# A change to a kernel

A Trainium2 kernel in raw Bass. Each change is traced through the code before it is run; then its result is given, and at the end why.

## The inputs

From the reference program:

~~~python
D_MODEL = 1024
BATCH = 1
SEQ = 256
DEPTH = 2
N_META = 16
N_MIXERS = 2
RMS_EPS = 1e-6
MLA_HEADS = 8
QK_NOPE = 128
QK_ROPE = 64
V_HEAD = 128
Q_LORA = 384
KV_LORA = 256
MLA_WIDTH = MLA_HEADS * V_HEAD
ROPE_BASE = 10000.0
Q_BLOCK = 128
MASK_VALUE = -1e30
LRU_WIDTH = 1024
LRU_BLOCKS = 4
LRU_BLOCK = LRU_WIDTH // LRU_BLOCKS
CONV_WIDTH = 4
LRU_C = 8.0
N_HEADS = 8
HEAD_DIM = 128
N_KV_HEADS = 2
ROPE_FRACTION_DIV = 4
ROPE_THETA = 500000.0
IDX_HEADS = 8
IDX_DIM = 64
TOPK_MAX = 256
CONF_WIDTH = D_MODEL
CONF_KERNEL = 31
SC_WIDTH = D_MODEL
SC_KERNEL = 3
FFN_DIM = 2816
FFN_KERNEL = 3
N_BRANCH = 3
NORM_EPS = 1e-6
Q_COLS = N_HEADS * HEAD_DIM
KV_COLS = N_KV_HEADS * HEAD_DIM
IQ_COLS = IDX_HEADS * IDX_DIM
IK_COLS = IDX_DIM
IW_COLS = IDX_HEADS
A_COLS = 2 * CONF_WIDTH
C_COLS = 3 * SC_WIDTH
G_COLS = N_BRANCH * D_MODEL
_IN_SIZES = (Q_COLS, KV_COLS, KV_COLS, IQ_COLS, IK_COLS, IW_COLS, A_COLS, C_COLS, G_COLS)
N_IN = sum(_IN_SIZES)
DEPTH_3 = 1
RET_HEADS = 4
def setup_inputs(seed=0):
    out = dict(first_inputs(seed))
    for name, value in second_inputs(seed + 1).items():
        if name != "x":
            out[name + "_2"] = value
    for name, value in third_inputs(seed + 2).items():
        if name != "x":
            out[name + "_3"] = value
    return out
def setup_inputs(seed=0):
    import zlib
    import numpy as np
    out = dict(_drawn_inputs(seed))
    spreads = {}
    factors = {'a_norm_g': 6.054,
     'a_q_norm_g': 8.0,
     'a_kv_norm_g': 8.0,
     'b_norm_g': 4.168,
     'b_b_rg': 8.0,
     'b_b_ig': 7.77,
     'q_norm_g_2': 5.581,
     'k_norm_g_2': 5.243,
     'conf_conv_b_2': 4.467,
     'conf_ln_b_2': 8.0,
     'ffn_conv_b_2': 4.617,
     'norm1_w_3': 6.365,
     'q_norm_w_3': 8.0,
     'k_norm_w_3': 8.0,
     'norm2_w_3': 5.666}
    for name, (base, spread) in spreads.items():
        noise = np.random.default_rng([zlib.crc32(name.encode()), seed]).standard_normal(out[name].shape)
        drawn = base * np.exp(spread * noise) if base else spread * noise
        out[name] = __import__('jax').numpy.asarray(drawn.astype(out[name].dtype))
    for name, factor in factors.items():
        out[name] = (out[name] * factor).astype(out[name].dtype)
    return out
~~~

## The kernel

This version passes the check below. Parts that the changes do not touch are left out, as marked.

~~~python
from collections import defaultdict
from contextlib import ExitStack, contextmanager
import numpy as np
import concourse.bass as bass
from concourse import mybir
F32 = mybir.dt.float32
ACT = mybir.ActivationFunctionType
ALU = mybir.AluOpType
AX = mybir.AxisListType
P = 128
D = 1024
ND = D // P
S = 256
META = 16
TA = S + META
NEG = -1e30
# ... lines 17 to 22 left out
CK = 31
# ... lines 24 to 38 left out
    def add(stage, weight, layer=0, **kw):
        out.append((stage, weight, layer, kw))
    def pl(stage, weight, layer, its, per, nk, cols_of, part=None):
        add(stage, weight, layer, its=its, n=per, size=nk * len(cols_of(0, 0)),
            part=part or (lambda w, it, q: columns(w, cols_of(it, q))))
# ... lines 44 to 46 left out
        add(stage, weight, layer, its=its, n=per, size=2048, part=lambda w, it, q: evens(w, col(it, q)))
# ... lines 48 to 64 left out
        part=lambda w, it, q: np.concatenate([np.concatenate(
            [v[2 * q + c].reshape(2, P, 256).transpose(1, 0, 2) for v in w], 2) for c in range(2)], 1))
# ... lines 67 to 106 left out
        part=lambda w, it, q: columns(w[q], span(0)))
    add("C.up", "w_ffn_gate_3+w_ffn_up_3", 0, its=10, n=2, size=2048,
        part=lambda w, it, q: evens(w[q], 256 * it + 256))
# ... lines 110 to 144 left out
    at = 0
# ... lines 146 to 150 left out
def pack_params(inputs):
    cols = []
    for name, n in SPEC:
# ... lines 154 to 163 left out
        else:
            k, c = v.shape
            cols.append(v.reshape(k, c // P, P).transpose(2, 1, 0).reshape(P, -1))
        assert cols[-1].shape[1] == n, name
# ... lines 168 to 171 left out
def rope_table(T, dim, rot, base, reps):
    half = rot // 2
    pos = np.arange(T, dtype=np.float32)
    inv = np.power(np.float32(base), -np.arange(0, rot, 2, dtype=np.float32) / np.float32(rot)).astype(np.float32)
    ang = (pos[:, None] * inv[None, :]).T
    c, s = np.ones((dim, T), np.float32), np.zeros((dim, T), np.float32)
    c[:half] = c[half:rot] = np.cos(ang)
    s[:half], s[half:rot] = -np.sin(ang), np.sin(ang)
    swap = np.zeros((dim, dim), np.float32)
    for i in range(half):
        swap[i, i + half] = swap[i + half, i] = 1
    for i in range(rot, dim):
        swap[i, i] = 1
    return np.tile(c, (reps, 1)), np.tile(s, (reps, 1)), np.kron(np.eye(reps, dtype=np.float32), swap)
CONST = {}
def constants():
    parts, at = [], 0
    def add(name, a):
        nonlocal at
        a = np.asarray(a, np.float32).reshape(P, -1)
        CONST[name] = (at, a.shape[1])
        at += a.shape[1]
        parts.append(a)
    add("ident", np.eye(P))
    add("ones", np.ones((P, P)))
    one, at_row = np.zeros((2, P, 32)), np.arange(P)
    one[0, :, 16], one[1, at_row, 16 + at_row // 64] = 1, 1
    add("pick", one[0])
    add("pick64", one[1])
    add("dup", np.concatenate([np.kron(np.ones((1, 2)), np.eye(64))] * 2, 0))
    for name, args in (("mla", (TA, ROPE, ROPE, 10000.0, 2)), ("attn", (S, 128, 32, 500000.0, 1)),
                       ("idx", (S, 64, 16, 500000.0, 2)), ("ret", (S, 128, 128, 10000.0, 1))):
# ... lines 204 to 210 stand in the diff
    causal = np.where(k <= q, 0.0, NEG)
    add("mask0", causal[0:128, 0:128])
    add("mask1", causal[128:256, 0:256])
    add("mask2", causal[256:384, 0:TA])
    lg = np.log1p(-np.exp2(-5.0 - np.arange(4, dtype=np.float32)))
# ... lines 216 to 233 left out
class Engine:
# ... lines 235 to 238 left out
    def value(self, sem, n, back=0):
        if self.loop is None:
            return n
        per = self.counts.turns.get((self.name, self.loop[0]), {}).get(sem, 0)
        return n if per == 0 else self.loop[1] * per + n
    def done(self, sem, event=None):
        self.count[sem] += 1
        if event is not None:
            turns = self.loop[2] if self.loop else 1
            per = self.counts.turns.get((self.name, self.loop[0]), {}).get(sem, 0) if self.loop else 0
            self.counts.events[event] = (sem, self.count[sem], per, turns, self.loop[0] if self.loop else None)
        return self.sems[sem], 1
    def step(self, event=None):
        return self.done(self.name + "_step", event)
    def at(self, event):
        sem, n, per, turns, loop = self.counts.event(event)
        if self.loop and loop == self.loop[0]:
            return self.sems[sem], (n if per == 0 else self.loop[1] * per + n)
        return self.sems[sem], n + per * (turns - 1)
    def at_turn(self, event, turn):
        sem, n, per, turns, loop = self.counts.event(event)
        return self.sems[sem], n + per * turn
    def at_turn_before(self, event):
        sem, n, per, turns, loop = self.counts.event(event)
        assert n > per or not self.counts.known, event
        return self.sems[sem], (self.loop[1] * per + (n - per) if per else n)
    def last(self, before=0):
        sem = self.name + "_step"
        return self.sems[sem], self.value(sem, self.count[sem] - before)
# ... lines 268 to 280 left out
    def frees(self, key, event=None):
# ... lines 282 to 285 left out
class Tensor(Engine):
# ... lines 287 to 290 left out
    def take(self, kind, key):
        b = self.turn[kind] % 4 + (4 if kind == "side" else 0)
        self.turn[kind] += 1
        what = f"use{b}"
        before = self.value(what, self.count[what])
        self.count[what] += 1
        turns = self.loop[2] if self.loop else 1
        per = self.counts.turns.get((self.name, self.loop[0]), {}).get(what, 0) if self.loop else 0
        self.counts.banks[key] = (b, self.count[what], per, turns, self.loop[0] if self.loop else None)
        self.before = before
        return b
    def emptied(self, key):
        return self.sems[f"bank_free{self.counts.banks[key][0]}"], self.before
    def side_done(self, key):
        return self.done("side_done", ("pe", key))
# ... lines 306 to 312 left out
def write_program(nc, wstream, params, consts, tokens, out, counts):
# ... lines 314 to 316 left out
    with ExitStack() as ctx:
        def sb(name, shape):
            return ctx.enter_context(nc.sbuf_tensor(name, shape, F32))
        def sem(name):
            return ctx.enter_context(nc.semaphore(name))
        ring = sb("ring", [P, 2, SLOT])
        cst = sb("cst", [P, CONSTANTS.shape[1]])
# ... lines 324 to 327 left out
        sq = sb("sq", [P, 10, TA])
# ... lines 329 to 333 left out
        zero = sb("zero", [P, 4])
# ... lines 335 to 337 left out
        at = [0]
# ... lines 339 to 343 left out
        psum = [ctx.enter_context(nc.psum_tensor(f"bank{b}", [P, 512], F32)) for b in range(8)]
        def C(name, rows=slice(0, P)):
            a, n = CONST[name]
            return cst[rows, a:a + n]
        def G(name, j):
            return par[:, bass.ds(PARAMS[name] + j, 1)]
        names = ["act_step", "dve_step", "pool_step", "main_done", "side_done",
# ... lines 351 to 356 stand in the diff
        FIRST = 2 * P
        gate, th = area(8, TA), area(8, TA)
        up = area(8, TA + 3)
        in_b = at[0]
        lat, latn = area(5, TA), area(5, TA)
        kr0, kr = area(1, TA), area(2, TA)
# ... lines 363 to 368 left out
        at[0] = in_b
        uc, tr, ti, aa, ty, hs, yb = (area(8, TA) for _ in range(7))
        xg_b = hs
        at[0] = 0
        cp, ac = area(8, S + CK - 1), area(8, S)
        sg = area(24, S)
        qk0, qk = area(10, S), area(10, S)
        v2 = area(2, 2 * P)
        iq0, iq, ik0, ik = area(4, S), area(4, S), area(1, S), area(1, S)
# ... lines 378 to 384 left out
        sel = area(2, S)
# ... lines 386 to 388 left out
        xg_l, xg_f = ya, qk0[:, 0:ND, :]
# ... lines 390 to 393 left out
        sum_ya_l, sum_mg_l = sums_of(arena[:, 0:16 * P]), sums_of(flat(qk)[:, 0:16 * P])
        mixed = {"h_res": flat(h_res[:, :, :])[:, 0:SLOT], "ya": flat(ya), "mg": flat(mg),
                 "iq": arena[:, 8 * (2 * S + CK - 1) + 24 * S + 20 * S + 4 * P:][:, 0:SLOT]}
        sum_down_l = sums_of(arena[:, 8 * (2 * S + CK - 1) + 24 * S:][:, 0:44 * P])
        at[0] = 0
# ... lines 399 to 420 left out
        for L in ("L0", "L1"):
            sums_at.update({(L, "x"): sum_x_l, (L, "ya"): sum_ya_l, (L, "mg"): sum_mg_l, (L, "up"): sum_up_l})
        for r, ks in enumerate(DOWN_PAIRS):
            for L, where in (("L0", sum_down_l), ("L1", sum_down_l), ("C", sum_down_c)):
# ... lines 425 to 433 left out
        def home_of(block):
# ... lines 435 to 437 left out
            return "c" if block[0] == "C" else {"a": "ya", "attn": "iq", "o": "iq", "up": "mg", "down": "mg"}[block[1]]
# ... lines 439 to 447 left out
        LN_G, LN_B = "conf_ln_g_2", "conf_ln_b_2"
        def inverse(key, T=S):
            return tmp[:, {"NKV": 0, "NQ": 2, "N3": 2}.get(key, 1), 0:T]
        def causal_heads(e, pe, mm, L, heads, q, k, v, block_of, beside=None, pair=False, ends=True):
            pr = probs3 if L == "C." else probs
# ... lines 453 to 459 stand in the diff
                mm(b, slice(0, P), slice(0, P), q(h)[:, 0:P], k(h)[:, 0:P])
                mm(b, slice(0, P), slice(P, P + S), q(h)[:, P:S], k(h)).then_inc(*e.side_done((L + "s", h)))
            def turned(h):
                pe.wait_ge(*e.at((L + "p", h)))
                b = e.take("side", (L + "pt", h))
                pe.wait_ge(*e.emptied((L + "pt", h)))
                for c in range(3):
                    ins = mm(b, slice(0, P), slice(P * c, P * c + P), pr[:, h % 2, P * c:P * c + P], C("ident"),
                             transpose=True)
                ins.then_inc(*e.side_done((L + "pt", h)))
            def output(h):
                rows = slice(0, P)
                pe.wait_ge(*e.at((L + "pts", h)))
                for event in ([(("C", "mv", 1, 0), part) for part in ("c11", "c12", "c22")] if pair else [(L + "v2",)]):
                    pe.wait_ge(*e.at(event))
                b = e.take("side", (L + "o", h))
                pe.wait_ge(*e.emptied((L + "o", h)))
                mm(b, rows, slice(0, S), v(h, 0), pts[:, h % 2, 0:S], True, False)
                mm(b, rows, slice(P, S), v(h, 1), pts[:, h % 2, S:S + P],
                   False, True).then_inc(*e.side_done((L + "o", h)))
            for h in range(heads + 1):
                if h < heads:
                    logits(h)
                    block_of(h)
                    turned(h)
                    if beside:
                        beside(h)
                if 1 <= h < heads or h >= 1 and ends:
                    output(h - 1)
            return output
# ... lines 490 to 536 left out
        def _(pe):
            e = Tensor("pe", pe, sems, counts)
            def mm(b, rows, cols, lhs, rhs, start=True, stop=True, transpose=False):
                o = psum[b][rows, cols]
                if transpose:
                    return pe.transpose(o, lhs, rhs)
                return pe.matmul(o, lhs, rhs, start=start, stop=stop, skip_group_check=True)
            def halves(stage, q, nk, widths, rhs, T, first=True, last=True, held=None, ready=None,
# ... lines 545 to 547 left out
                total = sum(widths)
# ... lines 549 to 551 left out
                def multiply(t, off, ks):
                    for k in ks:
                        if ready and k not in seen:
                            turn = isinstance(ready[k][0], tuple)
                            pe.wait_ge(*(e.at_turn(*ready[k]) if turn else e.at(ready[k])))
# ... lines 557 to 569 left out
                for part, (ks, meanwhile) in enumerate(split):
                    for t, width in enumerate(widths):
                        if first and part == 0:
                            banks.append(e.take("main", (stage, q, t)))
                            pe.wait_ge(*e.emptied((stage, q, t)))
# ... lines 575 to 593 left out
            def fast_block(block, key, plain, sums, first=True, last=True, held=None, ready=None, token_major=False):
# ... lines 595 to 598 left out
                def claim(half):
                    if first:
                        banks[half] = e.take("main", (key, half))
                        pe.wait_ge(*e.emptied((key, half)))
                def product(half, col, weight, act, opens=False):
                    for k in range(n):
                        one, two = (act(k), weight[:, k, :]) if token_major else (weight[:, k, :], act(k))
                        ins = mm(banks[half], slice(0, P), slice(P * col, P * col + P), one, two,
# ... lines 607 to 638 left out
            def turned_out(g, events):
# ... lines 640 to 642 left out
                for j in range(2):
                    pe.wait_ge(*e.at(("C", "x", events[j % len(events)])))
                    for t in range(2):
                        ins = mm(b, slice(0, P), slice(S * t + P * j, S * t + P * j + P), x_res[:, 2 * g + j, P * t:P * t + P],
# ... lines 647 to 659 left out
            def total(key, T, terms):
                b = e.take("side", (key, "sum"))
                pe.wait_ge(*e.emptied((key, "sum")))
                for n, (event, square) in enumerate(terms):
                    pe.wait_ge(*e.at(event))
                    ins = mm(b, slice(0, P), slice(0, T), C("ones"), square, n == 0, n == len(terms) - 1)
# ... lines 666 to 677 left out
            def row_sums(key, n, weights, per):
                b = e.take("side", (key, "sum"))
                pe.wait_ge(*e.emptied((key, "sum")))
                for j in range(n):
                    window = CONST[weights][0] + 16 - per * j
                    ins = mm(b, slice(0, 16), slice(0, S), cst[:, window:window + 16], sq[:, j, 0:S],
                             j == 0, j == n - 1)
                ins.then_inc(*e.side_done((key, "sum")))
            def row_spread(key, pairs, per):
                i0 = CONST["ident"][0]
                pe.wait_ge(*e.at((key, "inv")))
                for p in range(pairs):
                    b = e.take("side", (key, "spread", p))
                    pe.wait_ge(*e.emptied((key, "spread", p)))
                    for c in range(2):
                        for r in range(per):
                            row, n = i0 + per * (2 * p + c) + r, P // per
                            ins = mm(b, slice(n * r, n * r + n), slice(S * c, S * c + S),
                                     cst[:, row:row + 1].broadcast_to([P, n]), tmp[:, 0, 0:S])
                    ins.then_inc(*e.side_done((key, "spread", p)))
            def centre_sums(key, n, of, needs):
                for event in needs:
                    pe.wait_ge(*e.at(event))
                b = e.take("side", (key, "mean"))
                pe.wait_ge(*e.emptied((key, "mean")))
                for j in range(n):
                    ins = mm(b, slice(0, P), slice(0, S), C("ones"), of(j), j == 0, j == n - 1)
                ins.then_inc(*e.side_done((key, "mean")))
            def square_sums(key, n, first=0):
                b = e.take("side", (key, "var"))
                pe.wait_ge(*e.emptied((key, "var")))
                for j in range(n):
                    pe.wait_ge(*e.at((key, "sq", j)))
                    ins = mm(b, slice(0, P), slice(0, S), C("ones"), sq[:, first + j, 0:S], j == 0, j == n - 1)
                ins.then_inc(*e.side_done((key, "var")))
            def swapped(key, p, swap, src):
                b = e.take("side", (key, p))
                pe.wait_ge(*e.emptied((key, p)))
                for c in range(2):
                    ins = mm(b, slice(0, P), slice(S * c, S * c + S), C(swap), src[:, 2 * p + c, :])
                ins.then_inc(*e.side_done((key, p)))
# ... lines 719 to 735 left out
            pe.wait_ge(*e.emptied(("kr", 0)))
            mm(b, slice(0, P), slice(0, TA), C("dup", slice(0, ROPE)), kr0[0:ROPE, 0, :]).then_inc(*e.side_done(("kr", 0)))
            b = e.take("side", ("kr", 1))
            pe.wait_ge(*e.emptied(("kr", 1)))
            mm(b, slice(0, P), slice(0, TA), C("mla.dupswap", slice(0, ROPE)), kr0[0:ROPE, 0, :]).then_inc(*e.side_done(("kr", 1)))
# ... lines 741 to 743 left out
            for j in range(4):
                pe.wait_ge(*e.at(("qr0", 3)))
                b = e.take("side", ("qr", j))
                pe.wait_ge(*e.emptied(("qr", j)))
                mm(b, slice(0, P), slice(0, TA), C("mla.swap"), qr0[:, j, :]).then_inc(*e.side_done(("qr", j)))
            def heads_of(buf, j, q0):
                return buf[:, j:j + 2, :].rearrange("p n t -> p (n t)")[:, q0:q0 + P]
            def scores1(h):
# ... lines 752 to 754 left out
                for key, tiles in ((("s", h, 0), ((0, 0), (2, P))), (("s", h, 1), ((1, 0),))):
                    b = e.take("side", key)
                    pe.wait_ge(*e.emptied(key))
                    for t, c0 in tiles:
                        q0, nq, nk = QT[t]
                        mm(b, slice(0, P), slice(c0, c0 + nk), heads_of(qn, h, q0), kn[:, h, 0:nk], True, False)
                        ins = mm(b, slice(0, P), slice(c0, c0 + nk), heads_of(qr, h // 2, q0), kr[:, h % 2, 0:nk],
                                 False, True)
                    ins.then_inc(*e.side_done(key))
            def turned1(h):
# ... lines 765 to 767 left out
                pe.wait_ge(*e.emptied(("pt", h)))
# ... lines 769 to 775 left out
                mm(b, slice(0, P), slice(416, 432), prob1[:, 3 * (h % 2) + 2, 2 * P:2 * P + P], few).then_inc(*e.side_done(("pt", h)))
            def output1(h):
# ... lines 778 to 782 left out
                pe.wait_ge(*e.emptied(("o", h)))
# ... lines 784 to 787 left out
                mm(b, slice(0, P), slice(2 * P, TA), v(2), pt[:, 416:432], False, True).then_inc(*e.side_done(("o", h)))
# ... lines 789 to 791 left out
            for g in range(2):
# ... lines 793 to 795 left out
                for t, (q0, nq, _) in enumerate(QT):
                    b = e.take("main", ("A.v", g, t))
                    pe.wait_ge(*e.emptied(("A.v", g, t)))
                    for k in range(2):
                        ins = mm(b, slice(0, nq), slice(0, 512), latn[:, 3 + k, q0:q0 + nq],
                                 w[:, k, 512 * g:512 * g + 512], k == 0, k == 1)
                    ins.then_inc(*e.done(f"slot_done{slot}" if (g, t) == (1, 2) else "main_done", ("pe", ("A.v", g, t))))
            pe.wait_ge(*e.at(("prob1", "zero")))
# ... lines 804 to 819 left out
            for i in range(2):
# ... lines 821 to 823 left out
                for q in range(2):
                    for t in range(4):
                        key = ("B.rg", i, q, t)
                        b = e.take("main", key)
                        pe.wait_ge(*e.emptied(key))
                        for k in range(2):
                            ins = mm(b, slice(0, P), slice(0, TA), w[:, q, k, P * t:P * t + P], uc[:, 4 * i + 2 * q + k, :],
                                     k == 0, k == 1)
                        ins.then_inc(*e.done(f"slot_done{slot}" if (q, t) == (1, 3) else "main_done", ("pe", key)))
# ... lines 833 to 836 left out
            for l in range(2):
                L = f"L{l}."
                unscaled(L + "a0", ["N3", "L0.n1"] if l == 0 else [L + "n1"], xg_l, S)
# ... lines 840 to 843 left out
                blocks(L + "iq", 8, x256, S)
                halves(L + "ik", 0, 8, [72], x256, S)
                pe.wait_ge(*e.at((L + "qk", "sq", 9)))
                pe.wait_ge(*e.at((F, "cp", 2)))
                row_sums(L + "qk", 10, "pick", 1)
                pe.wait_ge(*e.at((L + "ik0",)))
                b = e.take("side", (L + "ik",))
                pe.wait_ge(*e.emptied((L + "ik",)))
                mm(b, slice(0, P), slice(0, S), C("dup", slice(0, 64)), ik0[0:64, 0, :])
                mm(b, slice(0, P), slice(S, 2 * S), C("idx.dupswap", slice(0, 64)),
                   ik0[0:64, 0, :]).then_inc(*e.side_done((L + "ik",)))
                i0 = CONST["ident"][0]
                b = e.take("side", (L + "iw",))
                pe.wait_ge(*e.emptied((L + "iw",)))
                for t in range(2):
                    ins = mm(b, slice(0, P), slice(8 * t, 8 * t + 8), ik0[64:72, 0, P * t:P * t + P],
                             cst[64:72, i0 + 64:i0 + 72])
                ins.then_inc(*e.side_done((L + "iw",)))
# ... lines 862 to 880 stand in the diff
                    n = P * (t + 1)
# ... lines 882 to 893 stand in the diff
                    pe.wait_ge(*e.at(event))
                def branch_block(h):
                    if h < 4:
                        halves(L + "conf", h, 8, [P, P], lambda k: yc[:, k, :], S)
                        return
                    if h == 4:
# ... lines 900 to 906 stand in the diff
                halves(L + "o0", 0, 8, [P, P], lambda k: mg[:, k, :], S,
                       ready=[(L + "attn0", "m", 0, t) for t in range(2)] + [(F, "m", k // 2) for k in range(6)], late=2)
                fast_stage(F, "o", 3, 1, of_tokens(mg), (F, "mg"), None)
                unscaled(L + "up0", [L + "n2"], xg_f, S)
                fast_ffn(f"L{l}", hf, 4)
# ... lines 912 to 915 left out
            pe.wait_ge(*e.at(("C.mqk", "sq", 7)))
# ... lines 917 to 921 left out
            for p in (0, 2, 1, 3):
                for part in ("c11", "c12", "c22"):
                    pe.wait_ge(*e.at((("C", "rqk", p, 0), part)))
                swapped("C.rot", p, "ret.swap", rqk0)
# ... lines 926 to 929 left out
            def decayed(h):
                pe.wait_ge(*e.at(("C.rqk", h // 2)))
                pe.wait_ge(*e.at(("C.rqk", 2 + h // 2)))
                b = e.take("side", ("C.rs", h))
                pe.wait_ge(*e.emptied(("C.rs", h)))
                mm(b, slice(0, P), slice(0, S), rqk[:, 4 + h, 0:P], rqk[:, h, :])
                mm(b, slice(0, P), slice(S, S + P), rqk[:, 4 + h, P:S], rqk[:, h, P:S]).then_inc(*e.side_done(("C.rs", h)))
            def retained(h):
# ... lines 938 to 941 left out
                b = e.take("side", ("C.ro", h))
                pe.wait_ge(*e.emptied(("C.ro", h)))
                p_ = decays3[:, h % 2, :]
                for c in range(2):
                    mm(b, slice(0, P), slice(S * c, S * c + S), rv[:, 0, 256 * h + P * c:256 * h + P * c + P],
                       p_[:, 0:S], True, False)
                    ins = mm(b, slice(0, P), slice(S * c + P, S * c + S),
                             rv[:, 1, 256 * h + P * c:256 * h + P * c + P], p_[:, S:S + P], False, True)
                ins.then_inc(*e.side_done(("C.ro", h)))
# ... lines 951 to 987 left out
        def _(act):
# ... lines 989 to 991 left out
            def out_of(key, dst, rows=P, T=S, func=ACT.Copy, event=None, free=True, **kw):
                act.wait_ge(*e.at(("pe", key)))
                b = e.bank_of(key)
                ins = act.activation(dst, psum[b][0:rows, 0:T], func, **kw)
                ins.then_inc(*(e.frees(key, event) if free else e.step(event)))
# ... lines 997 to 1009 left out
            def boundary(needs, key, buf, gain, xg):
                act.activation(small[:, 58:59], small[:, 62:63], ACT.Sqrt).then_inc(*e.step())
                tiles = 2 if needs[-1] == needs[-2] else 1
                for n in range(ND // tiles):
# ... lines 1014 to 1018 left out
                    for j in pair:
                        act.activation(sq[:, j, 0:buf.shape[2]], buf[:, j, :], ACT.Square).then_inc(*e.step((key, "sq", j)))
            plain_x = lambda stage: [(stage, "x", j) for j in range(ND)]
            fast_x = lambda L: [(L, "x", j // 2) for j in range(ND)]
            for j in range(ND):
                if j % 4 == 0:
                    act.wait_ge(tokens_in[j // 4], 16)
                act.activation(sq[:, j, :], h_res[:, j, :], ACT.Square).then_inc(*e.step(("N1", "sq", j)))
# ... lines 1027 to 1053 left out
            for g in range(2):
                if g == 1:
                    exp1(0)
                for t, (_, nq, _) in enumerate(QT):
                    if (g, t) == (0, 2):
                        act.wait_ge(*e.at(("vv", "zero")))
# ... lines 1060 to 1098 left out
            for j in range(ND):
                act.wait_ge(*e.at(("B.out", "x", j)))
                act.activation(xg_l[:, j, :], h_res[:, j, META:TA], ACT.Copy,
                               scale=gains_f[:, j:j + 1]).then_inc(*e.step(("L0.n1", "xg", j)))
                act.activation(sq[:, j, 0:S], h_res[:, j, META:TA], ACT.Square).then_inc(*e.step(("N3", "sq", j)))
                act.activation(sq_f[:, j, :], h_res[:, j, META:TA], ACT.Square,
                               scale=G("final_norm_g", j)).then_inc(*e.step(("L0.n1", "sq", j)))
            act.wait_ge(*e.at(("L0.n1", "mean")))
            act.activation(inverse("L0.n1"), inverse("L0.n1"), ACT.Sqrt, scale=1.0 / D).then_inc(*e.step(("L0.n1", "rms")))
# ... lines 1108 to 1146 left out
            for l in range(2):
# ... lines 1148 to 1151 left out
                for t in range(2):
                    act.wait_ge(*e.at((L + "ac0", t)))
                    act.activation(ac[:, t, :], ac[:, t, :], ACT.Tanh, scale=0.5).then_inc(*e.step((L + "ag0", t)))
                F = f"L{l}"
                for it in range(3):
# ... lines 1157 to 1160 left out
                    act.activation(flat(ac[:, 2 * it + 2:2 * it + 4, :]), flat(fo_p[1]), ACT.Tanh,
                                   scale=0.5).then_inc(*e.step((F, "ag", it)))
                with e.turns(L + "q", 2) as i:
                    for q in range(2):
                        for t in range(2):
                            j = 4 * i + 2 * q + t
                            out_of((L + "q", q, t), tile(qk0, j), event=(L + "q0", q, t))
                            act.wait_ge(*e.at((L + "q0", q, t)))
                            act.activation(tile(sq, j)[:, 0:S], tile(qk0, j), ACT.Square).then_inc(*e.step())
                for t in range(2):
                    out_of((L + "kv", 0, t), qk0[:, 8 + t, :], event=(L + "k0", t))
                    square(sq[:, 8 + t, 0:S], qk0[:, 8 + t, :], (L + "qk", "sq", 8 + t), (L + "k0", t))
                for t in range(2):
                    out_of((L + "kv", 1, t), v2[:, t, :], event=(L + "v2",))
# ... lines 1175 to 1180 stand in the diff
                b = e.bank_of((L + "qk", "sum"))
                act.activation(tmp[0:16, 0, 0:S], psum[b][0:16, 0:S], ACT.Sqrt, scale=1.0 / P,
# ... lines 1183 to 1188 stand in the diff
                for j in range(8):
                    act.wait_ge(*e.at((L + "z", j)))
                    act.activation(ac[:, j, :], yc[:, j, :], ACT.Tanh).then_inc(*e.step((L + "zt", j)))
                for c in range(2):
                    with e.turns(f"{L}cx{c}", 2) as i:
# ... lines 1194 to 1196 left out
                for t in range(2):
                    n = P * (t + 1)
                    for j in range(4):
                        if (t, j) >= (0, 2):
                            act.wait_ge(*e.at((L + "score", t - (j < 2), (j + 2) % 4)))
                        act.wait_ge(*e.at(("pe", (L + "idx", t, j))))
                        b = e.bank_of((L + "idx", t, j))
                        two = psum[b][:, :].rearrange("p (r n) -> p r n", r=2)[:, :, 0:n]
                        dst = rel[:, j % 2, :].rearrange("p (r n) -> p r n", r=2)[:, :, 0:n]
                        act.activation(dst, two, ACT.Relu).then_inc(*e.frees((L + "idx", t, j), (L + "rel", t, j)))
                act.wait_ge(*e.at((L + "yc", ND - 1)))
                with e.turns(L + "cb", 2) as i:
                    for q in range(2):
                        for t in range(2):
                            out_of((L + "cb", q, t), tile(ac, 4 * i + 2 * q + t), event=(L + "cbs", q, t))
                heads(L, probs, probt2, P ** -0.5,
                      lambda h: out_of((L + "o", h), ya[:, h, :], event=(L + "ya", h)))
                for part in ("attn", "o"):
# ... lines 1215 to 1258 left out
            act.wait_ge(*e.at(("C.mqk", "zero")))
# ... lines 1260 to 1331 left out
        def _(pool):
            e = Engine("pool", pool, sems, counts)
            pool.memset(sq[:, 8, 0:S], 0.0).then_inc(*e.step(("idle",)))
            pool.memset(small[:, 62:63], RMS_EPS).then_inc(*e.step())
            pool.memset(small[:, 63:64], GN_EPS).then_inc(*e.step())
            pool.memset(zero[:, :], 0.0).then_inc(*e.step(("memsets",)))
            pool.memset(kr[:, :, :], 0.0).then_inc(*e.step(("kr", "zero")))
            pool.memset(qn[:, 8, :], 0.0).then_inc(*e.step(("qn", "zero")))
            pool.memset(qr[:, 4, :], 0.0).then_inc(*e.step(("qr", "zero")))
            pool.memset(vv[:, 2, :], 0.0).then_inc(*e.step(("vv", "zero")))
            for h in range(2):
                pool.memset(prob1[:, 3 * h + 2, :], 0.0).then_inc(*e.step(("prob1", "zero")))
            def gather(key, T, squares):
                acc = squares[:, 0, 0:T]
                pool.wait_ge(*e.at((key, "sq", 0)))
                for j in range(1, ND - 2):
                    pool.wait_ge(*e.at((key, "sq", j)))
                    event = (key, "acc") if j == ND - 3 else (key, "part", j)
                    pool.tensor_tensor(out=acc, in0=acc, in1=squares[:, j, 0:T], op=ALU.add).then_inc(*e.step(event))
                    pool.wait_ge(*e.at(event))
            gather("N1", TA, sq)
            gather("N2", TA, sq)
            pool.wait_ge(*e.at(("N3", "sq", 0)))
            pool.wait_ge(*e.at(("L0.n1", "sq", 0)))
            for j in range(1, ND - 2):
                for key, squares in (("N3", sq), ("L0.n1", sq_f)):
                    event = (key, "acc") if j == ND - 3 else (key, "part", j)
                    pool.wait_ge(*e.at((key, "sq", j)))
                    if j > 1:
                        pool.wait_ge(*e.at((key, "part", j - 1)))
                    acc = squares[:, 0, 0:S]
                    pool.tensor_tensor(out=acc, in0=acc, in1=squares[:, j, 0:S], op=ALU.add).then_inc(*e.step(event))
            def mix(block):
# ... lines 1365 to 1372 left out
                if block[2:] == (0, 0) and block[1] in ("a", "attn", "o", "up", "mqk", "ret"):
# ... lines 1374 to 1384 left out
                pool.wait_ge(*e.at(("mix2", block)))
                pool.tensor_tensor(out=m[:, 3 * size:4 * size], in0=w[:, 3 * size:4 * size],
                                   in1=m[:, 2 * size:3 * size], op=ALU.subtract).then_inc(*e.step(("mixed", block)))
            for L in ("L0", "L1", "C"):
                if L != "L0":
                    gather(L + ".n1", S, sq)
# ... lines 1391 to 1396 stand in the diff
        def _(dve):
            e = Engine("dve", dve, sems, counts)
            def tile(buf, j):
                return buf[:, bass.ds(j, 1), :].rearrange("p o t -> p (o t)")
            def stt(out, a, scalar, b, op0, op1):
                return dve.scalar_tensor_tensor(out=out, in0=a, scalar=scalar, in1=b, op0=op0, op1=op1)
# ... lines 1403 to 1406 left out
            def scaled(key, norm, dst, rows=P, T=S, event=None, free=True):
                dve.wait_ge(*e.at(("pe", key)))
                b = e.bank_of(key)
                dve.tensor_tensor(dst, psum[b][0:rows, 0:T], inverse(norm, T)[0:rows], ALU.mult).then_inc(*e.frees(key, event))
# ... lines 1411 to 1426 left out
            def rotate(key, out, src, name, T, event, rows=slice(0, P)):
                dve.wait_ge(*e.at(("pe", key)))
                b = e.bank_of(key)
                dve.tensor_tensor(out, src, C(name + ".cos")[:, 0:T], ALU.mult).then_inc(*e.step())
                dve.wait_ge(*e.last())
                dve.tensor_tensor(tmp[:, 3, 0:T], psum[b][:, 0:T], C(name + ".sin")[:, 0:T], ALU.mult).then_inc(*e.frees(key, (key, "sin")))
                dve.wait_ge(*e.at((key, "sin")))
# ... lines 1434 to 1508 left out
            dve.tensor_tensor(tmp[:, 1, :], psum[b][:, 0:TA], C("mla.cos"), ALU.mult).then_inc(*e.frees(("kr", 0), ("krc",)))
            dve.wait_ge(*e.at(("pe", ("kr", 1))))
            b = e.bank_of(("kr", 1))
            dve.tensor_tensor(tmp[:, 3, :], psum[b][:, 0:TA], C("mla.sin"), ALU.mult).then_inc(*e.frees(("kr", 1), ("krs",)))
            dve.wait_ge(*e.at(("krc",)))
            dve.wait_ge(*e.at(("krs",)))
            dve.wait_ge(*e.at(("kr", "zero")))
# ... lines 1516 to 1521 left out
            def masked1(h):
                for t, (b_, c0) in enumerate(((0, 0), (1, 0), (0, P))):
# ... lines 1524 to 1528 left out
                    ins = dve.tensor_tensor_reduce(prob1[0:nq, 3 * (h % 2) + t, 0:nk], psum[b][0:nq, c0:c0 + nk],
                                                   C(f"mask{t}", slice(0, nq)), 1.0, NEG, ALU.add, ALU.max,
                                                   small[0:nq, 16 + k:17 + k])
                    if t == 0:
                        ins.then_inc(*e.step(("max1", h, t)))
                    else:
                        ins.then_inc(*e.frees(key, ("max1", h, t)))
# ... lines 1536 to 1557 left out
            dve.wait_ge(*e.at(("prob1", "zero")))
# ... lines 1559 to 1570 left out
            for j in range(ND):
                dve.tensor_scalar(up[:, j, 0:3], zero[:, 0:3], 0.0, None, ALU.mult).then_inc(*e.step())
# ... lines 1573 to 1642 left out
            dve.wait_ge(*e.at(("pe", ("L0.n1", "sum"))))
            b = e.bank_of(("L0.n1", "sum"))
            stt(inverse("L0.n1"), inverse("N3"), RMS_EPS * D, psum[b][:, 0:S], ALU.mult,
                ALU.add).then_inc(*e.frees(("L0.n1", "sum"), ("L0.n1", "mean")))
            def heads(L, pr, scale, mask, between=None, beside=None):
                def masked(h):
# ... lines 1649 to 1651 left out
                    for t, cols in enumerate((slice(0, P), slice(P, P + S))):
                        k = 8 * (h % 2) + t
                        ins = dve.tensor_tensor_reduce(pr[:, h % 2, cols], psum[b][:, cols], mask(t), 1.0, NEG,
                                                       ALU.add, ALU.max, small[:, 16 + k:17 + k])
                        if t == 0:
                            ins.then_inc(*e.step((L + "max", h, t)))
                        else:
                            ins.then_inc(*e.frees(key, (L + "max", h, t)))
# ... lines 1660 to 1663 left out
                def normalised(h):
# ... lines 1665 to 1668 left out
                    for t, cols in enumerate((slice(0, P), slice(P, P + S))):
# ... lines 1670 to 1694 left out
            def rotate_pair(key, p, out, src, name, event):
                cos, sin = (C(f"{name}.{f}")[:, 0:S].unsqueeze(1).broadcast_to([P, 2, S]) for f in ("cos", "sin"))
                o = out[:, 2 * p:2 * p + 2, :]
                dve.tensor_tensor(o, src[:, 2 * p:2 * p + 2, :], cos, ALU.mult).then_inc(*e.step((key, "cos", p)))
                dve.wait_ge(*e.at(("pe", (key, p))))
                b = e.bank_of((key, p))
                dve.tensor_tensor(tmp[:, 2:4, 0:S], psum[b][:, :].rearrange("p (n t) -> p n t", t=S), sin,
                                  ALU.mult).then_inc(*e.frees((key, p), (key, "sin", p)))
                dve.wait_ge(*e.at((key, "cos", p)))
# ... lines 1704 to 1709 stand in the diff
                dve.tensor_scalar(tmp[:, 2, 0:S], psum[b][:, 0:S], 1.0 / (P * n), None, ALU.mult).then_inc(*e.frees((key, "mean"), (key, "mu")))
                dve.wait_ge(*e.at((key, "mu")))
                for j in range(n):
                    dve.tensor_tensor(of(j), of(j), tmp[:, 2, 0:S], ALU.subtract).then_inc(*e.step((key, "c", j)))
            def gated_block(stage, q, first_gate, first, gates, dst):
# ... lines 1715 to 1742 left out
            def unite(key, out, cols, *after, token_major=False):
# ... lines 1744 to 1755 left out
                dve.tensor_tensor(partial[:, 1:3, :], y[:, P:3 * P].rearrange("p (n t) -> p n t", t=P),
                                  partial[:, 0:1, :].broadcast_to([P, 2, P]), ALU.add).then_inc(*e.step((key, "u34")))
                dve.wait_ge(*e.at((key, "u34")))
                dve.tensor_tensor(view[:, 1, 0, :], x[:, P:2 * P], u4, ALU.add).then_inc(*e.frees((key, "x"), (key, "c12")))
                dve.tensor_tensor(view[:, :, 1, :], y[:, 0:2 * P].rearrange("p (n t) -> p n t", t=P),
                                  partial[:, 2:3, :].broadcast_to([P, 2, P]), ALU.add).then_inc(*e.frees((key, "y"), (key, "c22")))
# ... lines 1762 to 1787 left out
            for l in range(2):
# ... lines 1789 to 1811 left out
                for it in range(3):
# ... lines 1813 to 1815 left out
                    stt(cp[:, 2 * it + 2:2 * it + 4, CK - 1:S + CK - 1], ac[:, 2 * it + 2:2 * it + 4, :], 1.0, fo_p[0],
                        ALU.add, ALU.mult).then_inc(*e.step((F, "cp", it)))
                dve.wait_ge(*e.at((F, "cp", 2)))
                dve.memset(tmp[:, 0, 0:S], 0.0).then_inc(*e.step((L + "qk", "zero")))
                with e.turns(L + "conv", 4) as i:
                    for t in range(2):
                        j = 2 * i + t
                        dve.tensor_scalar(tile(ac, j), tile(cp, j)[:, 0:S], G(g("conf_conv_w_2"), CK * j),
                                             G(g("conf_conv_b_2"), j), ALU.mult, ALU.add).then_inc(*e.step())
                    for k in range(1, CK):
                        for t in range(2):
                            j = 2 * i + t
                            dve.wait_ge(*e.last(1))
                            stt(tile(ac, j), tile(cp, j)[:, k:k + S], G(g("conf_conv_w_2"), CK * j + k), tile(ac, j),
                                   ALU.mult, ALU.add).then_inc(*e.step((L + "ac",)))
# ... lines 1831 to 1834 left out
                rows_inverse(L + "qk")
                dve.wait_ge(*e.at(("pe", (L + "ik",))))
                b = e.bank_of((L + "ik",))
                dve.tensor_tensor(ik[:, 0, :], psum[b][:, 0:S], C("idx.cos"), ALU.mult).then_inc(*e.step((L + "ikc",)))
                dve.tensor_tensor(tmp[:, 3, 0:S], psum[b][:, S:2 * S], C("idx.sin"), ALU.mult).then_inc(*e.frees((L + "ik",), (L + "iks",)))
                dve.wait_ge(*e.at((L + "ikc",)))
                dve.wait_ge(*e.at((L + "iks",)))
                dve.tensor_tensor(ik[:, 0, :], ik[:, 0, :], tmp[:, 3, 0:S], ALU.add).then_inc(*e.step((L + "ikr",)))
# ... lines 1843 to 1845 left out
                spread_norm(L + "qk", 5, lambda p: g("q_norm_g_2" if p < 4 else "k_norm_g_2"), qk0, qk0, L + "qkn")
                centred(L + "ln", 8, lambda j: ac[:, j, :])
                dve.wait_ge(*e.at((L + "ln", "rms")))
                dve.reciprocal(sq[:, 0, 0:S], sq[:, 0, 0:S]).then_inc(*e.step((L + "ln", "inv")))
                dve.wait_ge(*e.at((L + "ln", "inv")))
                for j in range(ND):
                    dve.tensor_tensor(ac[:, j, :], ac[:, j, :], sq[:, 0, 0:S], ALU.mult).then_inc(*e.step((L + "zn", j)))
# ... lines 1853 to 1867 stand in the diff
                    dve.tensor_tensor(scp[:, j, 2:S + 2], ys[:, j, :], scp[:, j, 2:S + 2], ALU.mult).then_inc(*e.step((L + "scp", j)))
                dve.wait_ge(*e.at((L + "iws",)))
                for t in range(2):
                    n = P * (t + 1)
                    score = tmp[:, t, 0:n]
                    for j in range(4):
# ... lines 1874 to 1898 left out
                for t in range(2):
                    n = P * (t + 1)
                    dve.wait_ge(*e.at((L + "kept", t)))
                    stt(sel[:, t, 0:n], pen[:, t, 0:n], NEG, C(f"mask{t}"), ALU.mult, ALU.add).then_inc(*e.step((L + "sel", t)))
                def branches_part(h):
# ... lines 1904 to 1907 left out
                    if h < 4:
# ... lines 1909 to 1919 left out
                        for t in range(2):
                            j = 2 * h + t
                            dve.wait_ge(*e.at((L + "tap", j, 2)))
                            dve.tensor_tensor(ys[:, j, :], ys[:, j, :], ac[:, j, :], ALU.mult).then_inc(*e.step((L + "ys", j)))
# ... lines 1924 to 1927 left out
                for t in range(2):
                    dve.wait_ge(*e.at((L + "sel", t)))
# ... lines 1930 to 2009 left out
            dve.memset(tmp[:, 0, 0:S], 0.0).then_inc(*e.step(("C.mqk", "zero")))
# ... lines 2011 to 2030 left out
            def rotated(p):
# ... lines 2032 to 2097 left out
                dve.tensor_tensor(mg3[:, tiles, :], mg3[:, tiles, :], tmp[:, 0:2, 0:S], ALU.add).then_inc(*e.step(("C", "m", it)))
# ... lines 2099 to 2133 left out
                dve.tensor_tensor(hf3[:, 2 * it + 2:2 * it + 4, :], fo3, fo_p[1], ALU.mult).then_inc(*e.step(("C", "hf", it + 1)))
# ... lines 2135 to 2172 left out
~~~

## The check

Each version is built for the chip and then run in the instruction-level simulator with its race detector on. The run must end, and the outputs must be finite and agree with the reference within bounds. A version can fail by a data race, a semaphore race, a deadlock, NaN or inf, wrong values, a read of memory that it has not written, or a refusal by the build. The simulator fills memory that was never written with NaN and refuses most reads of bytes that still belong to an earlier tile.

## Change 1, to the kernel above

~~~diff
--- before.py
+++ after.py
@@ -204,7 +204,8 @@
         c, s, w = rope_table(*args)
         add(name + ".cos", c)
         add(name + ".sin", s)
-        add(name + ".swap", w)
+        if name not in ("attn", "idx"):
+            add(name + ".swap", w)
         if name in ("mla", "idx"):
             add(name + ".dupswap", np.concatenate([np.kron(np.ones((1, 2)), w[:64, :64])] * 2, 0))
     q, k = np.arange(TA + 256)[:, None], np.arange(TA)[None, :]
@@ -351,6 +352,7 @@
                  "slot_done0", "slot_done1"] + [f"bank_free{b}" for b in range(8)]
         sems = {n: sem(n) for n in names}
         sems["landed0"], sems["landed1"] = sem("landed0"), sem("landed1")
+        iq_halves, qk_halves = sem("iq_halves"), sem("qk_halves")
         tables_in, params_in, gains_in, consts_in, stored = (
             sem(n) for n in ("tables_in", "params_in", "gains_in", "consts_in", "stored"))
         tokens_in = [sem(f"tokens_in{c}") for c in range(2)]
@@ -453,7 +455,7 @@
             pts = probt3 if L == "C." else probt2
             def logits(h):
                 for event in ([(L + "mqkn", h // 4), (L + "mqkn", 2 + h // 4)] if pair else
-                              [(L + "rotated", h // 2), (L + "rotated", 4)]):
+                              [(L + "rotated",)]):
                     pe.wait_ge(*e.at(event))
                 b = e.take("side", (L + "s", h))
                 pe.wait_ge(*e.emptied((L + "s", h)))
@@ -862,19 +864,15 @@
                 blocks(L + "g0", 8, x256, S)
                 blocks(L + "g1a", 8, x256, S)
                 row_spread(L + "qk", 5, 1)
-                centre_sums(L + "ln", 8, lambda j: ac[:, j, :], [(L + "ac",)])
+                centre_sums(L + "ln", 1, lambda j: sel[:, 0, :], [(L + "ln", "total")])
                 blocks(L + "g1b", 8, x256, S)
-                square_sums(L + "ln", 8)
-                for p in range(2):
-                    pe.wait_ge(*e.at((L + "iq0",)))
-                    swapped(L + "iq", p, "idx.swap", iq0)
-                for p in (4, 0):
-                    pe.wait_ge(*e.at((L + "qkn", p)))
-                    swapped(L + "rot", p, "attn.swap", qk0)
+                b = e.take("side", (L + "ln", "var"))
+                pe.wait_ge(*e.emptied((L + "ln", "var")))
+                for n, (event, j) in enumerate((((L + "ln", "acc"), 0), ((L + "ln", "sq", 6), 6), ((L + "ln", "sq", 7), 7))):
+                    pe.wait_ge(*e.at(event))
+                    ins = mm(b, slice(0, P), slice(0, S), C("ones"), sq[:, j, 0:S], n == 0, n == 2)
+                ins.then_inc(*e.side_done((L + "ln", "var")))
                 blocks(L + "cx0", 8, x256, S)
-                for p in (1, 2, 3):
-                    pe.wait_ge(*e.at((L + "qkn", p)))
-                    swapped(L + "rot", p, "attn.swap", qk0)
                 blocks(L + "cx1", 8, x256, S)
                 pe.wait_ge(*e.at((L + "ikr",)))
                 for t in range(2):
@@ -882,12 +880,12 @@
                     for j in range(4):
                         r, j2 = j // 2, j % 2
                         rows = slice(64 * r, 64 * r + 64)
-                        pe.wait_ge(*e.at((L + "iqr", j2)))
+                        pe.wait_ge(*e.at((L + "iqr",)))
                         b = e.take("side", (L + "idx", t, j))
                         pe.wait_ge(*e.emptied((L + "idx", t, j)))
                         for s_ in range(2):
                             ins = mm(b, slice(0, P), slice(S * s_, S * s_ + n),
-                                     iq[rows, 2 * j2 + s_, P * t:P * t + P], ik[rows, 0, 0:n])
+                                     iq0[rows, 2 * j2 + s_, P * t:P * t + P], ik[rows, 0, 0:n])
                         ins.then_inc(*e.side_done((L + "idx", t, j)))
                 blocks(L + "cb", 8, x256, S)
                 for event in [(L + "yc", j) for j in range(ND)]:
@@ -900,7 +898,7 @@
                         for j in range(ND):
                             pe.wait_ge(*e.at((L + "ys", j)))
                     halves(L + "sc", h - 4, 8, [P, P], lambda k: ys[:, k, :], S)
-                causal_heads(e, pe, mm, L, 8, lambda h: qk[:, h, :], lambda h: qk[:, 8 + h // 4, :],
+                causal_heads(e, pe, mm, L, 8, lambda h: qk0[:, h, :], lambda h: qk0[:, 8 + h // 4, :],
                              lambda h, t: v2[:, t, P * (h // 4):P * (h // 4) + P], branch_block)
                 halves(L + "attn0", 0, 8, [P, P], lambda k: ya[:, k, :], S, ready=[(L + "ya", h) for h in range(8)], late=2)
                 fast_stage(F, "attn", 3, 1, of_tokens(ya), (F, "ya"), None)
@@ -1175,6 +1173,11 @@
                 for q in range(2):
                     for t in range(2):
                         out_of((L + "iq", q, t), iq0[:, 2 * q + t, :], event=(L + "iq0",))
+                act.wait_ge(*e.at((L + "iq0",)))
+                act.wait_ge(*e.at(("iq", "zero")))
+                for r in (0, 64):
+                    for a, b in ((r, r + 8), (r + 8, r)):
+                        act.dma_start(iq[a:a + 8, :, :], iq0[b:b + 8, :, :]).then_inc(iq_halves, 16)
                 out_of((L + "ik", 0, 0), ik0[0:72, 0, :], rows=72, event=(L + "ik0",))
                 act.wait_ge(*e.at(("pe", (L + "qk", "sum"))))
                 act.wait_ge(*e.at((L + "qk", "zero")))
@@ -1183,6 +1186,10 @@
                                bias=small[0:16, 62:63]).then_inc(*e.frees((L + "qk", "sum"), (L + "qk", "rms")))
                 gates(L + "g0", 0)
                 gates(L + "g1a", 12, 1)
+                for p in range(5):
+                    act.wait_ge(*e.at((L + "qkn", p)))
+                for a, b in ((0, 16), (16, 0)):
+                    act.dma_start(qk[a:a + 16, :, :], qk0[b:b + 16, :, :]).then_inc(qk_halves, 16)
                 centred_squares(L + "ln", 8, lambda j: ac[:, j, :])
                 gates(L + "g1b", 16, 2)
                 root((L + "ln", "var"), sq[:, 0, 0:S], D, RMS_EPS, (L + "ln", "rms"))
@@ -1391,6 +1398,17 @@
                 for b in fast_blocks:
                     if b[0] == L and b[1:] == ("up", 0, 0):
                         gather(L + ".n2", S, sq)
+                    if b == (L, "attn", 0, 0):
+                        for n in range(4):
+                            pool.wait_ge(*e.at_turn((L + ".ac",), n))
+                            for j in range(max(2 * n, 1), 2 * n + 2):
+                                one = ac[:, 0, :] if j == 1 else sel[:, 0, :]
+                                event = (L + ".ln", "total") if j == 7 else (L + ".ln", "part", j)
+                                pool.tensor_tensor(out=sel[:, 0, :], in0=one, in1=ac[:, j, :], op=ALU.add).then_inc(*e.step(event))
+                                pool.wait_ge(*e.at(event))
+                        gather(L + ".ln", S, sq)
+                    if L == "L0" and b == ("L0", "attn", 0, 0):
+                        pool.memset(iq[:, :, :], 0.0).then_inc(*e.step(("iq", "zero")))
                     if b[0] == L:
                         mix(b)
         @block.vector
@@ -1704,6 +1722,13 @@
                 dve.wait_ge(*e.at((key, "sin", p)))
                 dve.tensor_tensor(o, o, tmp[:, 2:4, 0:S], ALU.add).then_inc(*e.step(event))
                 dve.wait_ge(*e.at(event))
+            def rotate_in_place(a, halves, name, rows, event):
+                cos, sin = (C(f"{name}.{f}", rows)[:, 0:S].unsqueeze(1).broadcast_to(a.shape) for f in ("cos", "sin"))
+                dve.tensor_tensor(halves, halves, sin, ALU.mult).then_inc(*e.step((event, "sin")))
+                dve.tensor_tensor(a, a, cos, ALU.mult).then_inc(*e.step((event, "cos")))
+                dve.wait_ge(*e.at((event, "sin")))
+                dve.wait_ge(*e.at((event, "cos")))
+                dve.tensor_tensor(a, a, halves, ALU.add).then_inc(*e.step(event))
             def centred(key, n, of):
                 dve.wait_ge(*e.at(("pe", (key, "mean"))))
                 b = e.bank_of((key, "mean"))
@@ -1853,15 +1878,13 @@
                 for j in range(ND):
                     dve.wait_ge(*e.at((L + "zn", j)))
                     dve.tensor_scalar(yc[:, j, :], ac[:, j, :], G(g(LN_G), j), G(g(LN_B), j), ALU.mult, ALU.add).then_inc(*e.step((L + "z", j)))
-                for p in range(2):
-                    rotate_pair(L + "iq", p, iq, iq0, "idx", (L + "iqr", p))
-                for p in (4, 0):
-                    rotate_pair(L + "rot", p, qk, qk0, "attn", (L + "rotated", p))
+                dve.wait_ge(iq_halves, 64 * (l + 1))
+                rotate_in_place(iq0[:, :, :], iq[:, :, :], "idx", slice(0, P), (L + "iqr",))
+                dve.wait_ge(qk_halves, 32 * (l + 1))
+                rotate_in_place(qk0[0:32, :, :], qk[0:32, :, :], "attn", slice(0, 32), (L + "rotated",))
                 for j in range(ND):
                     dve.wait_ge(*e.at((L + "zt", j)))
                     stt(yc[:, j, :], ac[:, j, :], 1.0, yc[:, j, :], ALU.add, ALU.mult).then_inc(*e.step((L + "yc", j)))
-                for p in (1, 2, 3):
-                    rotate_pair(L + "rot", p, qk, qk0, "attn", (L + "rotated", p))
                 for j in range(ND):
                     for q in range(2):
                         dve.wait_ge(*e.at((f"{L}cx{j // 4}", "in", q, j % 2)))
~~~

### Trace

Step 1, the hunks in order.
- constants: `attn.swap` and `idx.swap` leave `cst`; the dupswap tables stay.
- Two semaphores appear, `iq_halves` and `qk_halves`.
- `logits` waits on one event `(L + "rotated",)`.
- PE: the mean sum becomes one matmul over `sel[:, 0, :]`; the variance sum takes `sq` 0, 6, 7; the swap matmuls go.
- PE idx matmuls read `iq0`; `causal_heads` reads `qk0`.
- ACT: four DMAs `iq0` to `iq` after two waits, and two DMAs `qk0` to `qk` after the `qkn` waits.
- Pool: before `mix` of `(L, "attn", 0, 0)`, sums of `ac` into `sel`, `gather(L + ".ln", S, sq)`, then for L0 a memset of `iq`.
- DVE: `rotate_in_place` replaces `rotate_pair` for both tables.

Step 2, do the half swaps match the tables? `attn` has rot 32, so half is 16 and rows 0-15 exchange with 16-31. The DMAs use (0,16) and (16,0), and DVE works on rows 0:32. From row 32 on the cosine is 1 and the sine 0, so leaving those rows alone is right. `idx` has dim 64, rot 16, half 8, two copies: (0,8), (8,0), (64,72), (72,64). That agrees. The DMA slices take partitions from dim 0 only and cover 4x256 or 10x256 columns.

Step 3, the remaining rows of `iq`. DVE computes `halves * sin` over all 128 rows, so rows 16-63 and 80-127 need finite bytes, their sine being 0. In L0 the memset supplies zeros. In L1 the region holds what was there after L0; `mixed["iq"]` starts at column 8*542+6144+5120+512 = 16112, the start of `iq0`, so mixed weights may lie in `iq`. Finite values times 0 vanish. Nothing wrong follows in L1.

Step 4, the DMA counts. Four DMAs of 16 give 64 per layer, and DVE waits 64*(l+1). Two DMAs give 32, and DVE waits 32*(l+1). Each wait equals the total issued so far, so partial completions of one DMA cannot satisfy it early. The L1 DMAs are issued only after L1 events on `iq0` and `qkn`, which follow DVE's L0 use of the semaphores. The counts close.

Step 5, `rotate_in_place`. The sin product and the cos product touch different buffers, and the add waits for both. PE then waits on `(L + "iqr",)` and `(L + "rotated",)`. The event names used by DVE are the tuples `(L + "iqr",)` and `(L + "rotated",)`, the same ones. `a.shape` for `iq0` is [128, 4, 256], and the cos view broadcasts a middle dim to 4; for `qk0[0:32]` it is [32, 10, 256]. Both shapes fit.

Step 6, Pool's sum of `ac`. For n=0, j runs over range(1, 2): `ac0 + ac1` into `sel`. For n=1, j is 2, 3; for n=3, j is 6, 7, and 7 posts `(L + ".ln", "total")`. Names agree: Pool's L is "L0", so "L0.ln" equals PE's `L + "ln"` with L "L0.". `(L + ".ac",)` is posted in turns of the conv loop, so `at_turn(..., n)` gives the last count of turn n. All eight tiles are counted once. PE waits for `total` before the mean matmul. DVE's conv waits only on `(F, "cp", 2)` and earlier DVE work in the printed lines, so these Pool waits can be met without `iq` being zeroed.

Step 7, `gather(L + ".ln", S, sq)`. It first waits for `(key, "sq", 0)` and then for j = 1..5, posting `(key, "acc")` at j = 5. PE adds `sq` 0 after `acc`, plus 6 and 7. That covers all eight squares. Who posts `("L0.ln", "sq", 0)`? ACT does, through `centred_squares(L + "ln", 8, lambda j: ac[:, j, :])`; its body is left out, but it is the call on ACT that forms these squares, and the old `square_sums` waited on the same names.

Step 8, where does ACT stand when it reaches that call? ACT in L0 issues, in order: the `iq` block outputs, `act.wait_ge(*e.at((L + "iq0",)))`, `act.wait_ge(*e.at(("iq", "zero")))`, the four DMAs, `ik0`, the `qk` root, `gates(L + "g0", 0)`, `gates(L + "g1a", 12, 1)`, the five `qkn` waits, two DMAs, then `centred_squares`. So the squares lie behind the wait on `("iq", "zero")`.

Step 9, who posts `("iq", "zero")` and when? Only Pool: `pool.memset(iq[:, :, :], 0.0).then_inc(*e.step(("iq", "zero")))`. It stands under `if L == "L0" and b == ("L0", "attn", 0, 0)`, after the previous `if`, which ends with `gather(L + ".ln", S, sq)`. For L="L0" and that block both conditions hold, in that order. Pool's first gather instruction is `pool.wait_ge(*e.at((key, "sq", 0)))`.
This gives a cycle. Pool waits for ACT's square 0 before its memset. ACT waits for the memset before its square 0.

Step 10, can the count be met some other way? `e.step` counts `pool_step`, and `at` returns the exact count n of the memset. Pool's increments before it, gather's among them, reach at most n minus 1. Every Pool increment beyond the gather wait comes later in the same queue, so nothing else lifts the semaphore to n. Sequencer waits hold later instructions on that engine, so ACT cannot slip past. The cycle does not depend on timing.

Step 11, could the gather wait be met without ACT's blocked part? The squares read centred `ac`, which needs the mean in PSUM. Even with the mean present, the ACT queue stands at the `iq` wait. DVE would stop too, at `rows_inverse` for the qk root or at `(pe, (L + "ik",))`, since ACT has not written `ik0` or the root. PE stops on `ik0`. All engines end up waiting.

Step 12, the other places briefly. `sel[:, 0, :]` serves as scratch before the masks are written to it, and PE's mean read comes before the later `sel` write through the DVE chain. The guard of `mix` for the attn block lies in left-out lines, so whether it covers PE's new reads of `iq0` is not shown; those reads are in the same matmuls that read `ik`. No refusal by the build is visible, as the operands are legal and the constants shrink.

Step 13, weighing. The crossed order between Pool's gather and memset and ACT's wait and squares is certain on every schedule, and is met in the first local layer, before any output. The forecast is a hang in L0, with ACT held on `("iq", "zero")` and Pool held on `("L0.ln", "sq", 0)`.

Verdict before the run: it deadlocks (chance of passing: 3 in 100).

### Result

The version deadlocked.

~~~text
DeadlockException: Deadlock detected!
simulate(): machine quiescent with 8 timeline(s) still parked — deadlock:
  Core 0: ACT waits for PL, PL waits for ACT.
  The program has branches, so an instruction said to be still to come may never run.
  Core 0: ACT is stuck at I-10366 (DMACopy, kernel.py:1180): pool_step (Sem102) is 56 and must be >= 62. PL I-12504 (TensorTensor, kernel.py:1357) would add 1, but comes 1 instruction after I-12503, where PL is stuck; 476 more instructions would add to it.
  Core 0: PL is stuck at I-12503 (EventSemaphore, just before kernel.py:1357): act_step (Sem100) is 144 and must be >= 145. ACT I-10456 (Activation, kernel.py:998) would add 1, but comes 33 instructions after I-10366, where ACT is stuck; 452 more instructions would add to it.
  Core 0: PE is stuck at I-2383 (EventSemaphore, just before kernel.py:545): bank_free0 (Sem107) is 30 and must be >= 31. ACT I-10371 (Activation, kernel.py:993) would add 1, but comes 4 instructions after I-10366, where ACT is stuck; 93 more instructions would add to it.
  Core 0: SP is stuck at I-20543 (FusedRegOps, just before kernel.py:512): slot_done1 (Sem106) is 23 and must be >= 24. PE I-2418 (Matmult, kernel.py:545) would add 1, but comes 24 instructions after I-2383, where PE is stuck; 104 more instructions would add to it.
  Core 0: DVE is stuck at I-15598 (Reciprocal, kernel.py:1705): bank_free4 (Sem111) is 11 and must be >= 12. ACT I-10374 (Activation, kernel.py:1185) would add 1, but comes 7 instru
~~~

## Trying a fix

Step 9 found it. ACT, at the first `iq` DMA, needs pool_step 62: Pool's 56, five `gather` sums, then the `iq` memset. Pool, at `gather`'s first wait, needs act_step 145, square 0. The memset must precede `gather` but stay behind the `ac` waits that order it after earlier work.

~~~diff
--- before.py
+++ after.py
@@ -1407,7 +1407,7 @@
                                 pool.tensor_tensor(out=sel[:, 0, :], in0=one, in1=ac[:, j, :], op=ALU.add).then_inc(*e.step(event))
                                 pool.wait_ge(*e.at(event))
+                        if L == "L0":
+                            pool.memset(iq[:, :, :], 0.0).then_inc(*e.step(("iq", "zero")))
                         gather(L + ".ln", S, sq)
-                    if L == "L0" and b == ("L0", "attn", 0, 0):
-                        pool.memset(iq[:, :, :], 0.0).then_inc(*e.step(("iq", "zero")))
                     if b[0] == L:
                         mix(b)
~~~

The run shows Pool finishing all seven sums of `ac` while ACT stands at the DMA, so a memset placed after them raises pool_step to 57 and releases ACT; the squares then release `gather`. The waits on `ac` still order the memset after DVE's convolution, and so likely after the earlier stage's users of those bytes. The remaining risk is code the hang hid: the left-out guard of `mix`, and the second layer's reuse of `iq`. Chance of passing: 85 in 100.

The patched version passed the check.

The run confirms the new order in the simulator; the patched version was not run on a chip. The patch cures the fault and keeps the change. In L0, ACT's copies of `iq0` still cannot overlap DVE's convolution over `cp`; in L1 the count of the L0 memset is already reached, so that wait does not order them. "The memset must precede `gather`" is too strong: ACT's wait and copies could instead follow `centred_squares`. Nor did this run show that it must "stay behind the `ac` waits"; its users before the convolution rest on left-out lines.

## Why change 1 failed

The rule comes from the code and the message: a wait holds everything later on its engine, so two engines that each wait for a later increment of the other stop for good. Before the change ACT had no wait on Pool here in the printed lines, and PE formed both sums without Pool. A chip would hang too: the semaphore waits cannot be satisfied, which the hang-debugging page of the Trainium skill names as a usual cause of hangs.

The trace in hindsight. Steps 8 to 10 decided it: ACT's order, Pool's order, and the count that nothing else can raise. Step 11 is borne out for DVE: it stands at a Reciprocal whose missing `bank_free4` increment is ACT I-10374, the `qk` root. The `bank_free0` increment that PE lacks, ACT I-10371, is likely the `ik0` copy. Step 7 rested on the left-out body of `centred_squares`; Pool's need for ACT I-10456 supports it. Step 12 left the guard around `mix` open, and step 3 left old contents of `iq` in L1; the patched version keeps both and its run found no fault, which settles nothing for a chip.

To carry over. When one engine is made to wait for an increment of another, check each wait issued before that increment on its own queue, and whether any needs, directly or through a third engine, work that the waiting engine issues only after its wait.
